# A change to a kernel

A Trainium2 kernel in raw Bass. Each change is traced through the code before it is run; then its result is given, and at the end why.

## The inputs

From the reference program:

~~~python
D_MODEL = 1024
BATCH = 1
SEQ = 128
DEPTH = 2
DEC_BATCH = 1
DEC_SEQ = 256
PAST_LEN = 128
GRID_W = 64
CHUNK = 128
Q_BLOCK = 128
SGU_GROUPS = 4
SGU_WIDTH = 256
MLA_HEADS = 4
MLA_Q_LORA = 256
MLA_KV_LORA = 128
MLA_NOPE = 64
MLA_ROPE = 32
MLA_V = 64
NA_HEADS = 4
NA_HEAD_DIM = 64
NA_WIN_ROWS = 8
NA_WIN_COLS = 16
DIFF_HEADS = 4
DIFF_QK_DIM = 64
DIFF_V_DIM = 2 * DIFF_QK_DIM
N_BRANCHES = 4
PEER_HEADS = 8
PEER_N_KEYS = 128
PEER_N_EXPERTS = PEER_N_KEYS * PEER_N_KEYS
PEER_KEY_DIM = 256
PEER_TOPK = 16
PEER_TOKEN_BLOCK = 128
ROPE_THETA = 10000.0
LN_EPS = 1e-6
NEG_BIG = -1e30
DEEPNORM_ALPHA = (2 * DEPTH) ** 0.25
DEEPNORM_BETA = (8 * DEPTH) ** -0.25
SPLITS = (SGU_WIDTH, SGU_WIDTH,
          MLA_Q_LORA, MLA_KV_LORA, MLA_ROPE,
          NA_HEADS * NA_HEAD_DIM, NA_HEADS * NA_HEAD_DIM, NA_HEADS * NA_HEAD_DIM,
          DIFF_HEADS * 2 * DIFF_QK_DIM, DIFF_HEADS * 2 * DIFF_QK_DIM, DIFF_HEADS * DIFF_V_DIM)
IN_WIDTH = sum(SPLITS)
~~~

The reference program's inputs, by name, type and shape:

~~~text
x_prompt: float32 [1, 128, 1024]
x_sample: float32 [1, 256, 1024]
cache_mla_ckv: float32 [1, 2, 128, 128]
cache_mla_krope: float32 [1, 2, 128, 32]
cache_na_k: float32 [1, 2, 128, 4, 64]
cache_na_v: float32 [1, 2, 128, 4, 64]
cache_diff_k: float32 [1, 2, 128, 4, 128]
cache_diff_v: float32 [1, 2, 128, 4, 128]
c: float32 [1, 1024]
c_ctx: float32 [1024]
w_mod: float32 [2, 1024, 6144]
b_mod: float32 [2, 6144]
w_in: float32 [2, 1024, 3232]
sgu_norm_g: float32 [2, 256]
sgu_w: float32 [2, 4, 128, 128]
sgu_b: float32 [2, 4, 128]
mla_q_norm_g: float32 [2, 256]
mla_w_uq: float32 [2, 256, 384]
mla_kv_norm_g: float32 [2, 128]
mla_w_ukv: float32 [2, 128, 512]
na_rpb: float32 [2, 4, 15, 31]
diff_lambda_q1: float32 [2, 64]
diff_lambda_k1: float32 [2, 64]
diff_lambda_q2: float32 [2, 64]
diff_lambda_k2: float32 [2, 64]
diff_norm_g: float32 [2, 128]
w_branch_a: float32 [2, 256, 1024]
w_branch_b: float32 [2, 256, 1024]
w_branch_c: float32 [2, 256, 1024]
w_branch_d: float32 [2, 512, 1024]
w_gate: float32 [2, 1024, 4096]
b_gate: float32 [2, 4096]
w_out: float32 [2, 1024, 1024]
ln1_g: float32 [2, 1024]
ln1_b: float32 [2, 1024]
peer_w_q: float32 [2, 1024, 2048]
peer_subkeys: float32 [2, 8, 2, 128, 128]
peer_u: float32 [2, 16384, 1024]
peer_v: float32 [2, 16384, 1024]
ln2_g: float32 [2, 1024]
ln2_b: float32 [2, 1024]
~~~

## The kernel

This version passes the check below. Parts that the changes do not touch are left out, as marked.

~~~python
from contextlib import ExitStack
import math
import numpy as np
import concourse.bass as bass
from concourse import mybir
F32 = mybir.dt.float32
I32 = mybir.dt.int32
U32 = mybir.dt.uint32
ALU = mybir.AluOpType
ACT = mybir.ActivationFunctionType
AX = mybir.AxisListType
P = 128
D = 1024
KD = D // P
DEPTH = 2
NT = 3
GRID_W = 64
EPS = 1e-6
ALPHA = (2 * DEPTH) ** 0.25
HEADS = 4
NOPE, ROPE, MV = 64, 32, 64
MQK = NOPE + ROPE
NA_D = 64
DQK, DV = 64, 128
PH, TOPK, NKEYS = 8, 16, 128
NEXP = NKEYS * NKEYS
KSEL = PH * TOPK
NEG_BIG = -1e30
LOWEST = -3.0e38
IN_W = 3232
AU, AV, CQ, CKV, KR, NQ, NK, NV, DQ, DK, DVO = 0, 256, 512, 768, 896, 928, 1184, 1440, 1696, 2208, 2720
C_CKV, C_KR, C_NK, C_NV, C_DK, C_DV, C_W = 0, 128, 160, 416, 672, 1184, 1696
OUT_A, OUT_B, OUT_C, OUT_D = 0, 256, 512, 768
R_SG, R_KVG, R_DG, R_LAM, R_L1G, R_W = 0, 256, 384, 512, 768, 2816
C_BM, C_BG, C_SB, C_QG, C_LI, C_LO, C_L2, COLS = 0, 48, 80, 84, 86, 88, 89, 105
K_ID, K_MA, K_IO, K_C16, K_S16, K_C32, K_S32, K_EPS, K_ON, K_W = 0, 128, 384, 400, 432, 464, 528, 592, 593, 594
W_SLOT = 4 * 512
W_RING = 3
TT_FIRST = [0, 3, 7, 11]
B_NQ, B_NK, B_DQ, B_DK, TT_BLOCKS = 3, 5, 7, 11, 15
TT_SRC = [[CQ, CQ + 128, CKV], [NQ, NQ + 128, NK, NK + 128],
          [DQ + 128 * i for i in range(4)], [DK + 128 * i for i in range(4)]]
TT_CACHE = {0: [(2, C_CKV)], 1: [(2, C_NK), (3, C_NK + 128)], 3: [(i, C_DK + 128 * i) for i in range(4)]}
BRANCH_K = [2, 2, 2, 4]
HEAD_LAG = 2
P_BUFS = 6
S_UQ, S_UKV, S_SW, S_W = 0, 768, 1280, 1792
STAGES = [(0, (1, 2)), (0, (0,)), (1, (1, 2)), (1, (0,))]
LATENT, CONTEXT = (0, 2), (1, 3)
EXPERT_TILES = [(0, 1), (0, 2), (0, 0), (1, 1), (1, 2), (1, 0)]
TILE_NO = {lt: n for n, lt in enumerate(EXPERT_TILES)}
PAIR = 2
STEPS = KSEL // PAIR
ALL_STEPS = STEPS * len(EXPERT_TILES)
ALL_EXPERTS = PAIR * ALL_STEPS
LAG_GELU, LAG_WTS, LAG_DIAG, LAG_SUM = 1, 2, 3, 4
V_LAG = 6
SMALL = 8
TIGHT = 2
U_SMALL, V_SMALL, U_MORE, V_MORE = 4, 7, 5, 3
RINGS = U_SMALL + V_SMALL
MORE_AT = 15232
SHARE = [4, 4, 2, 4, 4, 4]
def by_vector(e):
    k, every = e % KSEL, SHARE[e // KSEL]
    return k >= 8 and k % every == every - 1
SUM_NO, _sums = [], {True: 0, False: 0}
for _e in range(ALL_EXPERTS):
    SUM_NO.append(_sums[by_vector(_e)])
    _sums[by_vector(_e)] += 1
def sums_before(e, vector):
    return sum(by_vector(i) == vector for i in range(e))
def row_slots(small, more, first_small, first_more):
    slot, use, before, last = [], [], [], {}
    for e in range(ALL_EXPERTS):
        n, k = e // KSEL, e % KSEL
        names = [first_small + i for i in range(small)] + ([first_more + i for i in range(more)] if n != TIGHT else [])
        s = names[k % len(names)]
        slot.append(s)
        use.append(1 + sum(1 for x in slot[:-1] if x == s))
        before.append(last.get(s))
        last[s] = e
    return slot, use, before
U_SLOT, U_USE, U_BEFORE = row_slots(U_SMALL, U_MORE, 0, RINGS)
V_SLOT, V_USE, V_BEFORE = row_slots(V_SMALL, V_MORE, U_SMALL, RINGS + U_MORE)
M_BANKS = 6
HEAD_GROUPS = 2
HG = PH // HEAD_GROUPS
TOPK_PIECES = 15
BEST_PIECE = 11
def spread(ap, axis, n):
    shape = list(ap.shape)
    shape[axis] = n
    return ap.broadcast_to(shape)
def heads_of(m):
    return [(i, kind, h) for kind in "BCD" for i in range(len(STAGES[m][1])) for h in range(HEADS)]
def head_step(m, w):
    heads = heads_of(m)
    scores = [("s", m, w, n) for n in range(2 if heads[w][1] == "D" else 1)] if w < len(heads) else []
    pt = [("pt", m, w - HEAD_LAG)] if 0 <= w - HEAD_LAG < len(heads) else []
    o = [("o", m, w - HEAD_LAG - 1)] if w > HEAD_LAG else []
    return scores, pt + o
def branch_items(m, b):
    ot = [("ot", m, b, k) for k in range(BRANCH_K[b])]
    out = []
    for half in range(2):
        gates = [("gate", m, b, 4 * half + n) for n in range(4)]
        products = [("br", m, b, 4 * half + n) for n in range(4)]
        if half == 0:
            out += {0: ot, 3: gates + ot}.get(b, ot + gates) + products
        else:
            out += gates + products
    if b == 3:
        out[len(out) // 2:len(out) // 2] = [("ln1_rows", m)] + [("gb", m, q) for q in range(2)]
    return out
def gates_first(m):
    return [("gate", m, 0, n) for n in range(4)]
def middle_order(m):
    heads = heads_of(m)
    per = len(heads) // 3
    for w in range(len(heads) + HEAD_LAG + 1):
        p = min(w // per, 2)
        i = w - p * per
        scores, rest = head_step(m, w)
        if i == 0:
            wait = HEAD_LAG + 1 if p else 0
            steps = per if p < 2 else per + HEAD_LAG + 1
            late = [x for x in branch_items(m, p) if x not in gates_first(m)]
            share = [[] for _ in range(steps)]
            for n, x in enumerate(late):
                share[wait + n * (steps - wait) // len(late)].append(x)
        yield from scores
        yield from share[i]
        yield from rest
def mod_stage(l, j):
    return 0 if l == 0 and j < 10 else 1
def modt(l, j):
    return ("modt", mod_stage(l, j), j, l)
def mod_items(l, parts):
    out, parts = [], list(parts)
    for n, j in enumerate(parts):
        if 4 <= j < 10:
            out += [("macc", mod_stage(l, j), j, k, l) for k in range(2)] + [modt(l, j)]
        else:
            out += [("mod", mod_stage(l, j), j, l)] + ([modt(l, parts[n - 1])] if n else [])
    return out if 4 <= parts[-1] < 10 else out + [modt(l, parts[-1])]
def stage_items(m):
    l, tiles = STAGES[m]
    T = len(tiles)
    blocks = T + (m in LATENT)
    out = [("begin", m)]
    if m == 0:
        out += mod_items(0, range(4))
    out += [("hT", m, i, q) for i in range(T) for q in range(2)]
    for j in range(7):
        out += [("proj", m, j, i) for i in range(T)]
        if m == 0 and j < 6:
            out += mod_items(0, [4 + j])
        if m == 1:
            out += [mod_items(0, (10, 11)), mod_items(1, range(4)), mod_items(1, [4]), mod_items(1, [5]), mod_items(1, [6]),
                    mod_items(1, [7]), mod_items(1, [8])][j]
    out += [("norms", m)] + gates_first(m)
    out += [("sgu", m, i) for i in range(T)]
    out += [("tt", m, i, g) for i in range(blocks) for g in range(4) if i < T or g in TT_CACHE]
    out += [("mq", m, i) for i in range(T)]
    out += [("kv", m, b) for b in range(blocks)]
    out += [("mqt", m, i) for i in range(T)]
    out += [("mkt", m, b) for b in range(blocks)]
    out += list(middle_order(m)) + [("outs", m)] + branch_items(m, 3)
    out += [("mix", m, j, i) for j in range(2) for i in range(T)]
    for i in range(T):
        out += [("ln1", m, i)] + [("h2T", m, i, q) for q in range(2)]
    out += [("h2", m, i, q) for i in range(T) for q in range(2)]
    for c in range(16):
        out.append(("pq", m, c))
        if m == 1 and c in (3, 7):
            out += mod_items(1, [9] if c == 3 else (10, 11))
    out += [("ps", m, i, q) for i in range(T) for q in range(4)]
    out += [("topk", m, i, g, n) for i in range(T) for g in range(HEAD_GROUPS) for n in range(TOPK_PIECES)]
    return out
WORK = [x for m in range(len(STAGES)) for x in stage_items(m)]
PLACE = {x: n for n, x in enumerate(WORK)}
def cost(x):
    T = len(STAGES[x[1]][1])
    return {"mod": 7, "modt": 1, "macc": 6, "hT": 1, "proj": 7, "norms": 12 * T, "gate": 1.8 * T, "sgu": 1, "tt": 1,
            "mq": 2, "kv": 1, "mqt": 1, "mkt": 1, "s": 1.5, "pt": 1, "o": 1, "ot": 1, "br": 0.6 * T, "outs": 8, "gb": 1.5,
            "mix": 7, "ln1": 9, "h2T": 2, "h2": 1, "pq": 1.8 * T, "ps": 1, "topk": 2.5}.get(x[0], 0)
def deal(first, last, steps):
    total = sum(cost(x) for x in WORK[first:last])
    out, done, n = [], 0.0, first
    for i in range(len(steps)):
        while n < last and done < total * (i + 1) / len(steps):
            done += cost(WORK[n])
            n += 1
        out.append(n)
    return out
def schedule():
    at = [0] * (ALL_STEPS + LAG_SUM)
    begin = [PLACE[("begin", m)] for m in range(4)] + [len(WORK)]
    spare = 12
    for late, early, lo, hi in ((0, 2, 0, 2 * STEPS), (2, 4, 3 * STEPS, 5 * STEPS)):
        body = range(lo, hi - spare)
        for n, place in zip(body, deal(PLACE[("topk", late, 0, 1, 2)], begin[early], body)):
            at[n] = place
        for n in range(hi - spare, hi + LAG_SUM):
            at[n] = begin[early]
    body = range(2 * STEPS + LAG_SUM, 3 * STEPS)
    for n, place in zip(body, deal(begin[2], PLACE[("topk", 2, 0, 0, 0)], body)):
        at[n] = place
    for n in range(5 * STEPS + LAG_SUM, ALL_STEPS + LAG_SUM):
        at[n] = len(WORK)
    assert at == sorted(at)
    return at
def finish_items(n):
    return [("fsum", n)] + [("fg", n, q) for q in range(2)] + [("fin", n)] + [("fl", n, q) for q in range(4)]
def program():
    at, g, out = schedule(), 0, []
    for place in range(len(WORK) + 1):
        while g < len(at) and at[g] <= place:
            out.append(("step", g))
            if g >= STEPS and g % STEPS == LAG_SUM - 1:
                out += finish_items(g // STEPS - 1)
            g += 1
        out += WORK[place:place + 1]
    return out
PROGRAM = program()
EXPERT_WORK = ("step", "fsum", "fg", "fin", "fl")
FIXED_BY = {"proj": "a", "gate": "a", "sgu": "v", "mq": "v", "kv": "a", "mqt": "v", "mkt": "a", "pt": "a", "ot": "a",
# ... lines 229 to 243 left out
NO_PSUM = ("begin", "macc", "norms", "outs", "ln1_rows", "ln1", "topk", "step", "fsum", "fin")
ITEMS = [x for x in PROGRAM if x[0] not in NO_PSUM]
INDEX = {x: n for n, x in enumerate(ITEMS)}
EVAC_BY = [evacuator(x) for x in ITEMS]
EVAC_COUNT = []
# ... lines 249 to 252 left out
ROWS = [x[1:] for x in WORK if x[0] == "s"]
ROW_NO = {x: n for n, x in enumerate(ROWS)}
LOCAL = {x: n - ROW_NO[(x[0], 0, 0)] for n, x in enumerate(ROWS)}
D_HEADS = [x for x in ROWS if heads_of(x[0])[x[1]][1] == "D" and x[2] == 0]
C_HEADS = [x for x in ROWS if heads_of(x[0])[x[1]][1] == "C" and x[0] in LATENT]
SLOTS = []
# ... lines 259 to 278 left out
SLOT_OF = {s: n for n, s in enumerate(SLOTS)}
# ... lines 280 to 296 left out
PACK = ([("mod", j, k) for j in range(12) for k in range(2)] + [("in", j, k) for j in range(7) for k in range(2)] + [("small",)]
# ... lines 298 to 300 left out
PACK_OF = {s: n for n, s in enumerate(PACK)}
def slot_width(s):
    if s[0] == "small":
        return S_W
    if s[0] == "branch":
        return BRANCH_K[s[2]] * 512
    if s[0] == "in":
        return 4 * min(512, IN_W - 512 * s[2])
    return W_SLOT
# ... lines 310 to 315 left out
        def take(n):
            at[0] += n
            return at[0] - n
        def region(o, n):
            assert o + n <= words
            return work[:, o:o + n]
# ... lines 322 to 379 left out
M_WORDS = 25952
def build(nc, a, outs):
    with ExitStack() as ctx:
        def sb(name, words, dt=F32):
            return ctx.enter_context(nc.sbuf_tensor(name, [P, words], dt))
        def sem(name):
            return ctx.enter_context(nc.semaphore(name))
# ... lines 387 to 401 left out
        acc = sb("acc", D)
        wdiag = sb("wdiag", SMALL * P)[:, :].rearrange("p (j n) -> p j n", j=SMALL)
        dots = sb("dots", SMALL)
        acts = sb("acts", SMALL)
        wts = sb("wts", SMALL)
        ring = sb("ring", RINGS * D)
        psum = ctx.enter_context(nc.psum_tensor("psum", [P, 8, 512], F32))
# ... lines 409 to 411 left out
        VIEW = [by_size[len(tiles)] for _, tiles in STAGES]
        def row(s):
            return ring[:, s * D:(s + 1) * D] if s < RINGS else work[:, MORE_AT + (s - RINGS) * D:MORE_AT + (s - RINGS + 1) * D]
        def h2_of(t):
            return h2a[:, :] if t == 0 else by_size[2].h2[:, t - 1, :]
# ... lines 417 to 430 left out
        got = [sem(f"got{i}") for i in range(RINGS + U_MORE + V_MORE)]
        dots_ready, gelu_ready, wts_ready, diags_made, rows_added, rows_acc = (
            sem(n) for n in ("dots_ready", "gelu_ready", "wts_ready", "diags_made", "rows_added", "rows_acc"))
        sums_ready, sums_free = sem("sums_ready"), sem("sums_free")
        def bank(name):
            return psum[:, INDEX[name] % M_BANKS, :]
        def full(eng, name):
            eng.wait_ge(psum_full, INDEX[name] + 1)
        def evacuated(eng, name):
            n = INDEX[name]
            eng.wait_ge({"v": dve_evac, "a": act_evac, "p": probs_ready}[EVAC_BY[n]], probs_count(name) if EVAC_BY[n] == "p" else EVAC_COUNT[n])
        def probs_count(name):
            return ROW_NO[name[1:]] + 1
        def all_evacuated(eng, names_):
            for who in "va":
                last = [n for n in names_ if EVAC_BY[INDEX[n]] == who]
                if last:
                    evacuated(eng, max(last, key=lambda n: INDEX[n]))
        def key_blocks(m):
            return list(range(VIEW[m].blocks))
        with nc.Block() as block:
# ... lines 452 to 478 left out
            def _(pe):
                pe.wait_ge(setup_loaded, 16 * 7)
                pe.wait_ge(silu_done, 1)
                def slot(s, k):
                    n = SLOT_OF[s]
                    pe.wait_ge(w_ready[n % W_RING], 16 * (n // W_RING + 1))
                    base, width = n % W_RING * W_SLOT, slot_width(s)
                    return wring[:, base:base + width].rearrange("p (k n) -> p k n", k=k)
                def room(name):
                    if INDEX[name] >= M_BANKS:
                        evacuated(pe, ITEMS[INDEX[name] - M_BANKS])
                    return bank(name)
                def expert_step(g):
                    p = g - LAG_SUM
                    if p < 0:
                        return
                    for e in range(PAIR * p, PAIR * (p + 1)):
                        if by_vector(e):
                            continue
                        if e % KSEL == 0 and e:
                            pe.wait_ge(sums_free, e // KSEL)
                        pe.wait_ge(got[V_SLOT[e]], 16 * V_USE[e])
                        pe.wait_ge(diags_made, SUM_NO[e] + 1)
                        for q in range(2):
                            last = nc.tensor.matmul(psum[:, 6 + q, :], wdiag[:, SUM_NO[e] % SMALL, :], row(V_SLOT[e])[:, 512 * q:512 * (q + 1)],
                                                    start=(e % KSEL == 0), stop=False)
                        last.then_inc(rows_added, 1)
                def expert_work(it):
# ... lines 507 to 509 left out
                    elif kind == "fsum":
                        pe.wait_ge(rows_acc, sums_before(KSEL * (n + 1), True))
                        for q in range(2):
                            last = nc.tensor.matmul(psum[:, 6 + q, :], ident, acc[:, 512 * q:512 * (q + 1)], start=False, stop=True)
                        last.then_inc(sums_ready, 1)
                    elif kind in ("fg", "fl"):
# ... lines 516 to 521 left out
                        for k in range(4):
                            col = modT[l][:, 40 + 4 * q + k, c:c + 1] if kind == "fg" else cols[:, l, C_L2 + 4 * q + k:C_L2 + 4 * q + k + 1]
                            last = nc.tensor.matmul(out[:, k * P:(k + 1) * P], spread(col, 1, P), ident, start=True, stop=True)
                        last.then_inc(psum_full, 1)
                for it in PROGRAM:
# ... lines 527 to 532 left out
                    T, N = v.T, v.N
# ... lines 534 to 541 left out
                    elif kind == "modt":
# ... lines 543 to 548 left out
                        for n in range(4):
                            if j < 4 or j >= 10:
                                last = nc.tensor.transpose(out[:, 2 * n:2 * n + 2], v.modacc[0:2, j % 2, n * P:(n + 1) * P], ident[0:2, 0:2])
                            else:
                                for c in range(2):
                                    last = nc.tensor.matmul(out[:, 2 * n + c:2 * n + c + 1], v.modacc[:, c, n * P:(n + 1) * P],
                                                            ones, start=True, stop=True)
                        last.then_inc(psum_full, 1)
                    elif kind in ("hT", "h2T"):
# ... lines 558 to 612 left out
                    elif kind == "gb":
# ... lines 614 to 618 left out
                        for k in range(4):
                            last = nc.tensor.matmul(out[:, k * P:(k + 1) * P], spread(modT[l][:, 16 + 4 * q + k, c:c + 1], 1, P), ident,
                                                    start=True, stop=True)
                        last.then_inc(psum_full, 1)
                    elif kind == "sgu":
# ... lines 624 to 627 left out
                        for g in range(4):
                            last = nc.tensor.matmul(out[:, g * 64:(g + 1) * 64], small[:, S_SW + g * P:S_SW + (g + 1) * P],
                                                    v.proj[:, i, AV + 64 * g:AV + 64 * (g + 1)], start=True, stop=True)
                        last.then_inc(psum_full, 1)
                    elif kind == "tt":
# ... lines 633 to 650 left out
                    elif kind == "kv":
# ... lines 652 to 654 left out
                        nc.tensor.matmul(out, v.TT[:, 2, b * P:(b + 1) * P], small[:, S_UKV:S_UKV + 512],
                                         start=True, stop=True).then_inc(psum_full, 1)
                    elif kind == "mqt":
                        i = it[2]
# ... lines 659 to 671 left out
                    elif kind == "s":
# ... lines 673 to 684 left out
                        else:
                            lo = 64 * n
                            q, k = v.TT[lo:lo + 64, B_DQ + h, i * P:(i + 1) * P], v.TT[lo:lo + 64, B_DK + h, 0:nk]
                        nc.tensor.matmul(out[:, 0:nk], q, k, start=True, stop=True).then_inc(psum_full, 1)
                    elif kind == "pt":
                        w = it[2]
# ... lines 691 to 751 left out
                    elif kind == "ps":
# ... lines 753 to 757 left out
                        for n in range(4):
                            c = 4 * q + n
                            last = nc.tensor.matmul(out[:, n * P:(n + 1) * P], v.qT[:, c, i * P:(i + 1) * P], sub[:, c, :], start=True, stop=True)
                        last.then_inc(psum_full, 1)
            @block.scalar
            def _(act):
                act.wait_ge(setup_loaded, 16 * 7)
                nc.scalar.activation(silu, silu, ACT.Silu).then_inc(silu_done, 1)
                def taken(ins):
                    return ins.then_inc(act_evac, 1)
                sq, psq = [0], [0]
                def square_roots(width, scale):
                    sq[0] += 1
                    act.wait_ge(sq_in, sq[0])
                    nc.scalar.activation(stat[:, 16:16 + width], stat[:, 0:width], ACT.Sqrt,
                                         bias=consts[:, K_EPS:K_EPS + 1], scale=scale).then_inc(sq_out, 1)
                def expert_step(g):
                    p = g - LAG_GELU
                    if 0 <= p < ALL_STEPS:
                        act.wait_ge(dots_ready, PAIR * (p + 1))
                        s = PAIR * p % SMALL
                        nc.scalar.activation(acts[:, s:s + PAIR], dots[:, s:s + PAIR], ACT.Gelu).then_inc(gelu_ready, 1)
                    p = g - LAG_DIAG
                    if 0 <= p < ALL_STEPS:
                        act.wait_ge(wts_ready, p + 1)
                        for e in range(PAIR * p, PAIR * (p + 1)):
                            if by_vector(e):
                                continue
                            d = SUM_NO[e]
                            if d >= SMALL:
                                act.wait_ge(rows_added, d - SMALL + 1)
                            nc.scalar.activation(wdiag[:, d % SMALL, :], ident, ACT.Identity, scale=wts[:, e % SMALL:e % SMALL + 1])\
                                .then_inc(diags_made, 1)
                def expert_work(it):
# ... lines 792 to 804 left out
                def shift_scale(it, sh, sc):
                    kind, m, i, q = it
                    l, tiles = STAGES[m]
                    c = min(tiles[0], 1)
                    full(act, it)
                    if m in LATENT:
                        evacuated(act, modt(l, 3 if kind == "hT" else 9))
                    for k in range(4):
                        n = 4 * q + k
                        last = nc.scalar.activation(VIEW[m].hT[:, n, i * P:(i + 1) * P], bank(it)[:, k * P:(k + 1) * P], ACT.Identity,
                                                    bias=modT[l][:, sh + n, c:c + 1], scale=modT[l][:, sc + n, c:c + 1])
                    taken(last)
                for it in PROGRAM:
# ... lines 818 to 823 left out
                    T, N = v.T, v.N
# ... lines 825 to 837 left out
                        full(act, it)
                        if it[3]:
                            full(act, modt(it[3], 9))
                        taken(nc.scalar.copy(v.modacc[0:2, it[2] % 2, :], bank(it)[0:2, :]))
                    elif kind == "modt" and it[2] >= 10:
                        full(act, it)
                        j = it[2]
                        l_ = it[3]
                        for n in range(4):
                            last = nc.scalar.activation(modT[l_][:, 4 * j + n, :], bank(it)[:, 2 * n:2 * n + 2], ACT.Identity,
                                                        bias=cols[:, l_, C_BM + 4 * j + n:C_BM + 4 * j + n + 1])
                        taken(last)
                    elif kind == "proj":
                        j, i = it[2:]
                        width = min(512, IN_W - 512 * j)
                        full(act, it)
                        taken(nc.scalar.activation(v.proj[:, i, 512 * j:512 * j + width], bank(it)[:, 0:width], ACT.Gelu if j == 0 else ACT.Copy))
                    elif kind == "norms":
                        square_roots(3 * T, 1.0)
                        if m in LATENT:
                            act.wait_ge(lam_in, l + 1)
                            nc.scalar.activation(stat[:, 48:50], stat[:, 46:48], ACT.Exp).then_inc(lam_out, 1)
                        else:
                            act.wait_ge(new_ready, l + 1)
                            for n, (c, width) in enumerate([(CKV, 128), (KR, 32), (NK, 256), (NV, 256), (DK, 512), (DVO, 512)]):
                                act.dma_start(outs[2 + n][l], v.proj[:, 0, c:c + width]).then_inc(stored, 16)
                    elif kind == "gate":
                        b, n = it[2:]
                        i = 8 * b + n
                        full(act, it)
                        if i >= 12:
                            act.wait_ge(merge_done, 24 * m + i - 11)
                        elif i >= 4:
                            evacuated(act, ("br", m, 0, i - 4))
                        elif i == 0:
                            act.wait_ge(cols_ready, DEPTH)
                            if m in LATENT:
                                evacuated(act, modt(l, 9))
                        taken(nc.scalar.activation(v.sg[:, n % 4, :], bank(it)[:, 0:N], ACT.Tanh, scale=0.5,
                                                   bias=cols[:, l, C_BG + i:C_BG + i + 1]))
                    elif kind == "tt" and it[3]:
                        i, g = it[2:]
                        full(act, it)
                        lo = 2 if (i == T and g == 1) else 0
                        b0 = TT_FIRST[g]
                        taken(nc.scalar.copy(v.TT[:, b0 + lo:b0 + 4, i * P:(i + 1) * P],
                                             bank(it)[:, lo * P:512].rearrange("p (b n) -> p b n", n=P)))
                    elif kind == "kv":
                        b = it[2]
                        full(act, it)
                        src = bank(it).rearrange("p (h n) -> p h n", h=HEADS)
                        nc.scalar.copy(v.KB[:, b, :, 0:NOPE], src[:, :, 0:NOPE])
                        taken(nc.scalar.copy(v.VB[:, b, :].rearrange("p (h n) -> p h n", h=HEADS), src[:, :, NOPE:NOPE + MV]))
                    elif kind == "mkt":
                        b = it[2]
                        full(act, it)
                        taken(nc.scalar.copy(v.MKT[0:MQK, :, b * P:(b + 1) * P], bank(it)[0:MQK, :].rearrange("p (h n) -> p h n", h=HEADS)))
                    elif kind == "s":
                        w, n = it[2:]
                        i, what, h = heads_of(m)[w]
                        nk = P * v.blocks
                        r, rr = LOCAL[(m, w, n)], ROW_NO[(m, w, n)]
                        if r >= P_BUFS:
                            full(act, ("pt",) + ROWS[rr - P_BUFS][0:2])
                        act.wait_ge(negmax_ready, rr + 1)
                        if what == "C" and m in LATENT:
                            src, scale = v.nbs[:, C_HEADS.index((m, w, 0)) % 2, 0:nk], 1.0
                        else:
                            src, scale = bank(it)[:, 0:nk], (MQK if what == "B" else 64) ** -0.5
                        nc.scalar.activation(v.PB[r % P_BUFS][:, 0:nk], src, ACT.Exp, bias=stat[:, 64 + r:65 + r], scale=scale,
                                             accum_out=stat[:, 112 + r:113 + r]).then_inc(probs_ready, 1)
                    elif kind == "pt":
                        w = it[2]
                        full(act, it)
                        if w >= 2:
                            full(act, ("o", m, w - 2))
                        taken(nc.scalar.copy(v.PT[w % 2], bank(it)[:, 0:P * v.blocks].rearrange("p (b n) -> p b n", n=P)))
                    elif kind == "ot":
                        b, n = it[2:]
                        full(act, it)
                        if n == 0 and b >= 2:
                            full(act, ("o", m, HEADS * T * b - 1))
                        taken(nc.scalar.copy(v.outT[b][:, n, :], bank(it)[:, 0:N]))
                    elif kind == "outs":
                        square_roots(T * HEADS, 1.0 / DV)
                    elif kind == "ln1_rows":
                        full(act, ("ot", m, 3, 3))
                        act.dma_start(v.ln1, a["rows"][l:l + 1, R_L1G:R_W].broadcast_to([P, 2 * D])).then_inc(ln1_in, 16)
                    elif kind == "gb":
                        full(act, it)
                        taken(nc.scalar.mul(v.gains[:, it[2] * 512:(it[2] + 1) * 512], bank(it), 0.5))
                    elif kind == "ln1":
                        square_roots(1, 1.0)
                        square_roots(1, 1.0)
                    elif kind == "h2" and it[3] == 0:
                        full(act, it)
                        taken(nc.scalar.copy(h2_of(tiles[it[2]])[:, 0:512], bank(it)))
                    elif kind == "pq" and it[2] % 2 == 0:
                        full(act, it)
                        taken(nc.scalar.copy(v.qT[:, it[2], :], bank(it)[:, 0:N]))
                    elif kind == "ps" and it[3] % 2 == 0:
                        i, q = it[2:]
                        full(act, it)
                        taken(nc.scalar.copy(v.S[i][:, 4 * q:4 * q + 4, :], bank(it).rearrange("p (c n) -> p c n", n=P)))
                    elif kind == "topk" and it[4] == BEST_PIECE:
                        t = tiles[it[2]]
                        act.wait_ge(best_ready, HEAD_GROUPS * TILE_NO[(l, t)] + it[3] + 1)
                        gt = gates[:, t * KSEL + it[3] * HG * TOPK:t * KSEL + (it[3] + 1) * HG * TOPK]
                        nc.scalar.activation(gt, gt, ACT.Exp).then_inc(gate_exp, 1)
            @block.vector
            def _(dve):
                dve.wait_ge(setup_loaded, 16 * 7)
                steps = [0]
                def step(ins):
                    steps[0] += 1
                    ins.then_inc(dve_step, 1)
                def sync():
                    dve.wait_ge(dve_step, steps[0])
                def link(ins):
                    step(ins)
                    sync()
                def taken(ins):
                    return ins.then_inc(dve_evac, 1)
                sq, psq = [0], [0]
                def roots(width):
                    sync()
                    sq[0] += 1
                    dve.sem_inc(sq_in, 1)
                    dve.wait_ge(sq_out, sq[0])
                    link(nc.vector.reciprocal(stat[:, 32:32 + width], stat[:, 16:16 + width]))
                bn = stat[:, 160:256]
                def mean_var(slot_, src, width):
                    nb = (width + 511) // 512
                    part = bn[:, 12 * (slot_ % 3):12 * (slot_ % 3) + 6 * nb]
                    for i in range(nb):
                        step(nc.vector.bn_stats(part[:, 6 * i:6 * i + 6], src[:, i * (width // nb):(i + 1) * (width // nb)]))
                    sync()
                    link(nc.vector.bn_aggr(bn[:, 36 + 2 * slot_:38 + 2 * slot_], part))
                    step(nc.vector.tensor_copy(stat[:, slot_:slot_ + 1], bn[:, 37 + 2 * slot_:38 + 2 * slot_]))
                def expert_step(g):
                    if g < ALL_STEPS:
                        l, t = EXPERT_TILES[g // STEPS]
                        if g % STEPS == 0:
                            m = [n for n, (l_, ts) in enumerate(STAGES) if l_ == l and t in ts][0]
                            evacuated(dve, ("h2", m, STAGES[m][1].index(t), 0))
                            evacuated(dve, ("h2", m, STAGES[m][1].index(t), 1))
                        for e in range(PAIR * g, PAIR * (g + 1)):
                            u = row(U_SLOT[e])
                            dve.wait_ge(got[U_SLOT[e]], 16 * U_USE[e])
                            nc.vector.tensor_tensor_reduce(u, u, h2_of(t), 1.0, 0.0, ALU.mult, ALU.add,
                                                           dots[:, e % SMALL:e % SMALL + 1]).then_inc(dots_ready, 1)
                    p = g - LAG_WTS
                    if 0 <= p < ALL_STEPS:
                        e = PAIR * p
                        s, tk = e % SMALL, EXPERT_TILES[e // KSEL][1] * KSEL + e % KSEL
                        dve.wait_ge(gelu_ready, p + 1)
                        if e >= SMALL:
                            dve.wait_ge(diags_made, sums_before(e - SMALL + PAIR, False))
                        nc.vector.tensor_tensor(wts[:, s:s + PAIR], acts[:, s:s + PAIR], gates[:, tk:tk + PAIR], ALU.mult).then_inc(wts_ready, 1)
                        for e in range(PAIR * p, PAIR * (p + 1)):
                            if by_vector(e):
                                add_row(e)
                def add_row(e):
                    n, w, v_row = e // KSEL, wts[:, e % SMALL:e % SMALL + 1], row(V_SLOT[e])
                    dve.wait_ge(wts_ready, e // PAIR + 1)
                    dve.wait_ge(got[V_SLOT[e]], 16 * V_USE[e])
                    if SUM_NO[e] == sums_before(KSEL * n, True):
                        if n:
                            dve.wait_ge(sums_ready, n)
                        ins = nc.vector.tensor_scalar(acc[:, :], v_row, w, None, ALU.mult)
                    else:
                        dve.wait_ge(rows_acc, SUM_NO[e])
                        ins = nc.vector.scalar_tensor_tensor(out=acc[:, :], in0=v_row, scalar=w, in1=acc[:, :], op0=ALU.mult, op1=ALU.add)
                    ins.then_inc(rows_acc, 1)
                def expert_work(it):
                    kind, n = it[0:2]
                    if kind == "step":
                        expert_step(n)
                        return
                    l, t = EXPERT_TILES[n]
                    xt = x[:, t, :]
                    if kind == "fg":
                        q = it[2]
                        if q == 0:
                            dve.wait_ge(sums_ready, n + 1)
                        evacuated(dve, it)
                        link(nc.vector.tensor_tensor(psum[:, 6 + q, :], psum[:, 6 + q, :], acc[:, 512 * q:512 * (q + 1)], ALU.mult))
                        xs = x[:, t, 512 * q:512 * (q + 1)]
                        link(nc.vector.scalar_tensor_tensor(out=xs, in0=xs, scalar=ALPHA, in1=psum[:, 6 + q, :], op0=ALU.mult, op1=ALU.add))
                        if q:
                            dve.sem_inc(sums_free, 1)
                    elif kind == "fin":
                        for i in range(2):
                            step(nc.vector.bn_stats(pstat[:, 8 + 6 * i:14 + 6 * i], xt[:, 512 * i:512 * (i + 1)]))
                        sync()
                        link(nc.vector.bn_aggr(pstat[:, 20:22], pstat[:, 8:20]))
                        link(nc.vector.tensor_copy(pstat[:, 0:1], pstat[:, 21:22]))
                        psq[0] += 1
                        dve.sem_inc(psq_in, 1)
                        dve.wait_ge(psq_out, psq[0])
                        link(nc.vector.reciprocal(pstat[:, 2:3], pstat[:, 1:2]))
                    elif kind == "fl":
                        q = it[2] % 2
                        xs = xt[:, 512 * q:512 * (q + 1)]
                        full(dve, it)
                        if it[2] < 2:
                            ins = nc.vector.scalar_tensor_tensor(out=xs, in0=xs, scalar=pstat[:, 20:21], in1=bank(it), op0=ALU.subtract, op1=ALU.mult)
                        else:
                            evacuated(dve, ("fl", n, q))
                            ins = nc.vector.scalar_tensor_tensor(out=xs, in0=xs, scalar=pstat[:, 2:3], in1=bank(it), op0=ALU.mult, op1=ALU.add)
                        taken(ins)
                        if it[2] == 3:
                            evacuated(dve, it)
                            dve.sem_inc(x_ready, 1)
                def normalised(m, i, k):
                    nc.vector.tensor_scalar(VIEW[m].xn[:, i, :], x[:, STAGES[m][1][i], :], bn[:, 36 + 2 * k:37 + 2 * k], stat[:, 32 + k:33 + k],
                                            ALU.subtract, ALU.mult).then_inc(xn_ready, 1)
                def shift_scale(it, sh, sc):
                    kind, m, i, q = it
                    l, tiles = STAGES[m]
                    c = min(tiles[0], 1)
                    full(dve, it)
                    if m in LATENT:
                        evacuated(dve, modt(l, 3 if kind == "hT" else 9))
                    for k in range(4):
                        n = 4 + k
                        last = nc.vector.tensor_scalar(VIEW[m].hT[:, n, i * P:(i + 1) * P], bank(it)[:, k * P:(k + 1) * P],
                                                       modT[l][:, sc + n, c:c + 1], modT[l][:, sh + n, c:c + 1], ALU.mult, ALU.add)
                    taken(last)
                def mod_products(m, j, half, l):
                    v = VIEW[m]
                    if half == 0:
                        full(dve, modt(l, j - 1))
                    n = SLOT_OF[("mod", m, l, j, half)]
                    dve.wait_ge(w_ready[n % W_RING], 16 * (n // W_RING + 1))
                    w = wring[:, n % W_RING * W_SLOT:(n % W_RING + 1) * W_SLOT].rearrange("p (k n) -> p k n", k=4)
                    for k in range(4):
                        for c in range(2):
                            s_ = silu[:, 4 * half + k, c:c + 1]
                            if half == 0 and k == 0:
                                ins = nc.vector.tensor_scalar(v.modacc[:, c, :], w[:, k, :], s_, None, ALU.mult)
                            else:
                                dve.wait_ge(dve_step, steps[0] - 1)
                                ins = nc.vector.scalar_tensor_tensor(out=v.modacc[:, c, :], in0=w[:, k, :], scalar=s_,
                                                                     in1=v.modacc[:, c, :], op0=ALU.mult, op1=ALU.add)
                            step(ins)
                    if half == 1:
                        sync()
                        dve.sem_inc(macc_ready, 1)
                def rotate(dst, src, t, groups, half, kc, ks, hold):
                    cs = spread(consts[:, kc + (t - 1) * half:kc + t * half].unsqueeze(1), 1, groups)
                    sn = spread(consts[:, ks + (t - 1) * half:ks + t * half].unsqueeze(1), 1, groups)
                    x1, x2 = src[:, :, 0:half], src[:, :, half:2 * half]
                    bufs = [hold[:, i * groups * half:(i + 1) * groups * half].rearrange("p (g n) -> p g n", g=groups) for i in range(4)]
                    for b_, (u, w) in zip(bufs, [(x1, cs), (x2, sn), (x2, cs), (x1, sn)]):
                        step(nc.vector.tensor_tensor(b_, u, w, ALU.mult))
                    sync()
                    step(nc.vector.tensor_tensor(dst[:, :, 0:half], bufs[0], bufs[1], ALU.subtract))
                    return nc.vector.tensor_tensor(dst[:, :, half:2 * half], bufs[2], bufs[3], ALU.add)
                def norms(m):
                    v, (l, tiles) = VIEW[m], STAGES[m]
                    T = v.T
                    all_evacuated(dve, [("proj", m, j, i) for j in range(7) for i in range(T)])
                    for i in range(T):
                        mean_var(i, v.proj[:, i, AV:AV + 256], 256)
                        for n_, (c, width) in enumerate([(CQ, 256), (CKV, 128)]):
                            n = T + T * n_ + i
                            mean_var(n, v.proj[:, i, c:c + width], width)
                            sync()
                            link(nc.vector.scalar_tensor_tensor(out=stat[:, n:n + 1], in0=bn[:, 36 + 2 * n:37 + 2 * n],
                                                                scalar=bn[:, 36 + 2 * n:37 + 2 * n],
                                                                in1=bn[:, 37 + 2 * n:38 + 2 * n], op0=ALU.mult, op1=ALU.add))
                    roots(3 * T)
                    if m in LATENT:
                        dve.wait_ge(rows_in, 16 * (l + 1))
                    for i in range(T):
                        av = v.proj[:, i, AV:AV + 256]
                        step(nc.vector.tensor_scalar(av, av, bn[:, 36 + 2 * i:37 + 2 * i], stat[:, 32 + i:33 + i], ALU.subtract, ALU.mult))
                        cq = v.proj[:, i, CQ:CQ + 256]
                        step(nc.vector.tensor_scalar(cq, cq, stat[:, 32 + T + i:33 + T + i], None, ALU.mult))
                        ck = v.proj[:, i, CKV:CKV + P]
                        step(nc.vector.scalar_tensor_tensor(out=ck, in0=ck, scalar=stat[:, 32 + 2 * T + i:33 + 2 * T + i],
                                                            in1=rows[:, R_KVG:R_KVG + P], op0=ALU.mult, op1=ALU.mult))
                    sync()
                    for i in range(T):
                        av = v.proj[:, i, AV:AV + 256]
                        step(nc.vector.tensor_tensor(av, av, rows[:, R_SG:R_SG + 256], ALU.mult))
                    sync()
                    if m not in LATENT:
                        dve.sem_inc(new_ready, 1)
                    else:
                        for i, t in enumerate(tiles):
                            qk = v.proj[:, i, DQ:DQ + 1024].rearrange("p (g n) -> p g n", g=16)
                            link(rotate(qk, qk, t, 16, 32, K_C32, K_S32, v.hold))
                            kr = v.proj[:, i, KR:KR + 32].rearrange("p (g n) -> p g n", g=1)
                            link(rotate(kr, kr, t, 1, 16, K_C16, K_S16, v.hold))
                    dve.sem_inc(norms_ready, 1)
                    if m in LATENT:
                        for i in range(2):
                            q1 = rows[:, R_LAM + 128 * i:R_LAM + 128 * i + 64]
                            k1 = rows[:, R_LAM + 128 * i + 64:R_LAM + 128 * i + 128]
                            step(nc.vector.tensor_tensor(q1, q1, k1, ALU.mult))
# ... lines 1140 to 1147 left out
                def ln1(m, i):
                    v, (l, tiles) = VIEW[m], STAGES[m]
                    xt = x[:, tiles[i], :]
                    if i == 0:
                        dve.wait_ge(ln1_in, 16 * (m + 1))
                    mean_var(0, xt, D)
                    roots(1)
                    link(nc.vector.scalar_tensor_tensor(out=xt, in0=xt, scalar=bn[:, 36:37], in1=v.ln1[:, 0:D], op0=ALU.subtract, op1=ALU.mult))
                    link(nc.vector.scalar_tensor_tensor(out=xt, in0=xt, scalar=stat[:, 32:33], in1=v.ln1[:, D:2 * D], op0=ALU.mult, op1=ALU.add))
                    mean_var(0, xt, D)
                    roots(1)
                    normalised(m, i, 0)
# ... lines 1160 to 1236 left out
                for it in PROGRAM:
# ... lines 1238 to 1243 left out
                    T, N = v.T, v.N
# ... lines 1245 to 1316 left out
                    elif kind == "s":
# ... lines 1318 to 1323 left out
                        if what == "C" and m in LATENT:
# ... lines 1325 to 1331 left out
                            evacuated(dve, it)
                            nc.vector.tensor_reduce(nm, v.nbs[:, c % 2, :], AX.X, ALU.max, negate=True).then_inc(negmax_ready, 1)
                        else:
                            link(nc.vector.tensor_reduce(nm, bank(it)[:, 0:nk], AX.X, ALU.max, negate=True))
                            nc.vector.tensor_scalar(nm, nm, (MQK if what == "B" else 64) ** -0.5, None, ALU.mult).then_inc(negmax_ready, 1)
                    elif kind == "pt":
# ... lines 1338 to 1417 left out
            def _(pool):
                pool.wait_ge(setup_loaded, 16 * 7)
                def ask(table, e, slot):
                    at = EXPERT_TILES[e // KSEL][1] * KSEL + e % KSEL
                    index = bass.IndirectOffsetOnAxis(ap=experts[:, at:at + 1], axis=0)
                    pool.indirect_dma_start(row(slot), None, a[table], index).then_inc(got[slot], 16)
                def ask_v(e):
                    b = V_BEFORE[e]
                    if b is not None:
                        pool.wait_ge(rows_acc if by_vector(b) else rows_added, SUM_NO[b] + 1)
                    ask("peer_v", e, V_SLOT[e])
                v_next = 0
# ... lines 1430 to 1444 left out
_OUTS = [(1, 128, 1024), (1, 256, 1024), (2, 128, 128), (2, 128, 32), (2, 128, 256), (2, 128, 256), (2, 128, 512), (2, 128, 512)]
_SHAPES = [(1, 128, 1024), (1, 256, 1024), (1, 2, 128, 128), (1, 2, 128, 32), (1, 2, 128, 4, 64), (1, 2, 128, 4, 64),
           (1, 2, 128, 4, 128), (1, 2, 128, 4, 128)]
def shape_constants():
# ... lines 1449 to 1454 left out
    c[:, K_MA:K_MA + 256] = np.tile(np.where(inside, 0.0, NEG_BIG), (2, 4))
# ... lines 1456 to 1469 left out
    def put(key, block):
        pack[:, PACK_OF[key], :, 0:block.shape[-1]] = block
    def rows_of(w, col, width, k0, nk):
        block = w[:, k0 * P:(k0 + nk) * P, col:col + width].reshape(DEPTH, nk, P, width)
        return block.transpose(0, 2, 1, 3).reshape(DEPTH, P, nk * width)
# ... lines 1475 to 1512 left out
def kernel(**inputs):
    import concourse.bacc as _bacc
    from concourse.bass_utils import run_bass_kernel_spmd as _run
    nc = _bacc.Bacc("TRN2", target_bir_lowering=False, num_devices=1)
    arrays = {f"in_{n}": w for n, w in layouts({k: np.asarray(w) for k, w in inputs.items()}).items()}
    a = {n[3:]: nc.dram_tensor(n, w.shape, F32, kind="ExternalInput").ap() for n, w in arrays.items()}
    outs = [nc.dram_tensor(f"out_{i}", s, F32, kind="ExternalOutput").ap() for i, s in enumerate(_OUTS)]
    build(nc, a, outs)
    r = _run(nc, [arrays], core_ids=[0])
    return tuple(r.results[0][f"out_{i}"].reshape(s) for i, s in enumerate(_SHAPES))
~~~

## The check

Each version is built for the chip and then run in the instruction-level simulator with its race detector on. The run must end, and the outputs must be finite and agree with the reference within bounds. A version can fail by a data race, a semaphore race, a deadlock, NaN or inf, wrong values, a read of memory that it has not written, or a refusal by the build. The simulator fills memory that was never written with NaN and refuses most reads of bytes that still belong to an earlier tile. The race detector takes semaphore waits and drains, with what follows from them, as order. Queue order serves between TensorE's matmuls and transposes, except in the row-tile case below; on another engine it does not order a compute instruction's write after an earlier compute instruction's read, whatever the distance. It also counts as data races, when nothing orders them, two engines on one PSUM bank and 32-partition quadrant, reads included; two matmuls from different row tiles of one tiling mode into one bank and quadrant; and two Pool instructions in which different Q7 cores both read or both write the same 16 partitions, the cores being counted from each operand's start partition. A wait on an engine's compute instruction covers its earlier compute instructions. Most reads of SBUF or PSUM bytes last written under another tensor's name are refused, padding included.

## Change 1, to the kernel above

~~~diff
--- before.py
+++ after.py
@@ -60,10 +60,10 @@
 U_SMALL, V_SMALL, U_MORE, V_MORE = 4, 7, 5, 3
 RINGS = U_SMALL + V_SMALL
 MORE_AT = 15232
-SHARE = [4, 4, 2, 4, 4, 4]
+SHARE = [4, 4, 1, 4, 4, 4]
 def by_vector(e):
     k, every = e % KSEL, SHARE[e // KSEL]
-    return k >= 8 and k % every == every - 1
+    return k >= 2 * LAG_SUM and k % every == every - 1
 SUM_NO, _sums = [], {True: 0, False: 0}
 for _e in range(ALL_EXPERTS):
     SUM_NO.append(_sums[by_vector(_e)])
@@ -993,7 +993,11 @@
                         dve.wait_ge(gelu_ready, p + 1)
                         if e >= SMALL:
                             dve.wait_ge(diags_made, sums_before(e - SMALL + PAIR, False))
+                        if e >= SMALL and sums_before(e - SMALL + PAIR, True):
+                            dve.wait_ge(rows_acc, sums_before(e - SMALL + PAIR, True))
                         nc.vector.tensor_tensor(wts[:, s:s + PAIR], acts[:, s:s + PAIR], gates[:, tk:tk + PAIR], ALU.mult).then_inc(wts_ready, 1)
+                    p = g - LAG_SUM
+                    if 0 <= p < ALL_STEPS:
                         for e in range(PAIR * p, PAIR * (p + 1)):
                             if by_vector(e):
                                 add_row(e)
~~~

### Trace

1. Hunks in order.
 - `SHARE[2]` goes from 2 to 1, which touches tile 2 (e 256..383): `SUM_NO`, the rows_acc, rows_added and diags_made counts, and acc.
 - `k >= 8` becomes `k >= 2 * LAG_SUM`.
 - A rows_acc wait is added before the wts write.
 - `add_row` moves from pair g-2 to pair g-4 on Vector; it touches acc, the V rows and wts.

2. The threshold: `LAG_SUM` is 4, so 2*4 = 8 and nothing changes. With every = 1, `k % 1 == 0` always holds, so in tile 2 k 0..7 stay on TensorE and 120 rows go to Vector. `start=(e % KSEL == 0)` still occurs at e=256, so bank 6/7 accumulation opens properly and `fsum` closes it.

3. Could wts be overwritten while a delayed add_row still needs it? At g=10, p=8 and e=16, so slots 0,1 are rewritten; they held e=8,9. `sums_before(10, True)` counts vector rows through e=9, and there are none yet. In tile 2 at g=140, p=138 and e=276: rows through 269 (pair 134) were added at step 138. The wait `dve.wait_ge(rows_acc, ...)` names work already issued on Vector, so it orders the write after the read without stalling on the future. ACT's reads are covered by the diags_made wait.

4. Are acts and dots still protected? wts for pair p reads acts at step p+2. Gelu of pair p+4 waits for dots_ready from step p+4, which covers Vector's earlier instructions. Dots of pair p+4 follow the gelu_ready wait of step p+2. Both close.

5. The acc chain and the finish: tile 2's last pair is 191, now added at g=195, and `g % STEPS == LAG_SUM - 1` puts the finish items right after step 195. `fsum` waits for `sums_before(384, True)`, already issued by then. Tile 3's first vector row is k=11 (pair 197), added at step 201 after the finish, behind `sums_ready`. In tile 2 consecutive rows 264, 265 each wait on rows_acc = SUM_NO. Acc is ordered.

6. V-row reuse: `ask_v` waits for rows_acc of SUM_NO[b]+1 when b is a vector row, so no row is overwritten early. The later add_row delays that release, however. Vector releases b only in step b//2+4, after it has waited for the U rows of that same step, up to e = 2*(b//2+4)+1.

7. Can Pool wait for a release that needs a U row Pool has not yet requested? Within tile 2 there are 7 V slots, so V(e') has b = e'-7. With b even the release needs U up to b+9 = e'+2. With `V_LAG = 6`, V(e') comes about six experts behind U, so e'+2 is already requested. In the ten-slot tiles b is older. Tile 1 to 2: e'=259 has slot 3, b=251, which needs U 259. Those close.

8. Tile 2 to 3: tile 2 ends with k=126 in slot 126%7 = 0 and k=127 in slot 1. Tile 3's k=0 (e'=384) uses slot 0, so b=382, a distance of 2. Now `by_vector(382)` is True; before, 126%2 = 0 made it a TensorE row. add_row(382) is pair 191, run at step 195, where Vector first waits for `got[U_SLOT[e]]` of e=390 and 391. V(384) therefore needs U(391), which is e'+7.

9. Pool's loop is partly left out (after `v_next = 0`). `V_LAG = 6` read as experts puts V(384) beside U(390), before U(391). Read as pairs (12 experts), the old code would stall in tile 2: U(e) needs dots(e-4), behind add_row of e-9, while V would have reached only e-13. So experts it is. If the loop instead emptied V before a new tile, V(383) with b=376 would need step 192 and U(384,385), also unrequested.

10. Under either reading Pool waits at `pool.wait_ge(rows_acc ...)` for Vector, while Vector waits for a U row queued behind that wait on Pool. Only a loop lagging by seven would escape. Previously 382 needed only the wts of step 193, hence U up to 387, plus TensorE's and ACT's own progress.

11. Weighing: the wts, dots, acts and acc orders hold, and operands remain legal because the instructions are the same. The leading fault is the cycle at the tile 2/3 boundary, met on every schedule if the lag is six experts. The hidden Pool loop leaves some doubt. A hang is forecast.

Verdict before the run: it deadlocks (chance of passing: 30 in 100).

### Result

The version deadlocked.

~~~text
DeadlockException: Deadlock detected!
simulate(): machine quiescent with 18 timeline(s) still parked — deadlock:
  Core 0: PL waits for DVE, DVE waits for PL.
  Core 0: PL is stuck at I-23483 (RegisterMove, just before kernel.py:1427): rows_acc (Sem161) is 172 and must be >= 173. DVE I-17371 (TensorScalarPtr, kernel.py:1014) would add 1, but comes 7 instructions after I-17361, where DVE is stuck; 97 more instructions would add to it.
  Core 0: DVE is stuck at I-17361 (CustomDveAnt, kernel.py:987): got0 (Sem137) is 992 and must be >= 1008. PL I-23489 (DMACopy, kernel.py:1427) would add 16, but comes 4 instructions after I-23483, where PL is stuck; 44 more instructions would add to it.
  Core 0: SP is stuck at I-471
~~~

## Trying a fix

Step 9's drained-tile alternative is the fault: `rows_acc` 173 is expert 376, awaited by V(383); `got0` 1008 is the 63rd use of slot 0, U(384), queued behind it. Vector needs `add_row` ahead of its U waits, which also shortens step 8's cycle. The message is cut at SP.

~~~diff
--- before.py
+++ after.py
@@ -976,4 +976,9 @@
                     step(nc.vector.tensor_copy(stat[:, slot_:slot_ + 1], bn[:, 37 + 2 * slot_:38 + 2 * slot_]))
                 def expert_step(g):
+                    p = g - LAG_SUM
+                    if 0 <= p < ALL_STEPS:
+                        for e in range(PAIR * p, PAIR * (p + 1)):
+                            if by_vector(e):
+                                add_row(e)
                     if g < ALL_STEPS:
                         l, t = EXPERT_TILES[g // STEPS]
@@ -997,9 +1002,4 @@
                             dve.wait_ge(rows_acc, sums_before(e - SMALL + PAIR, True))
                         nc.vector.tensor_tensor(wts[:, s:s + PAIR], acts[:, s:s + PAIR], gates[:, tk:tk + PAIR], ALU.mult).then_inc(wts_ready, 1)
-                    p = g - LAG_SUM
-                    if 0 <= p < ALL_STEPS:
-                        for e in range(PAIR * p, PAIR * (p + 1)):
-                            if by_vector(e):
-                                add_row(e)
                 def add_row(e):
                     n, w, v_row = e // KSEL, wts[:, e % SMALL:e % SMALL + 1], row(V_SLOT[e])
~~~

At step 192, row 376 is added before the wait for U(384), so V(383) is released. V(384) then needs row 382 at step 195, hence U only through 389, which a lag of six has requested. Within tile 2, V(e) needs U through e at most. Counts, the `wts` order and the finish after step 195 stay. The risk is a left-out wait at a stage boundary or a race the hang hid; a pass is likely. Chance of passing: 87 in 100.

The patched version passed the check.

The pass confirms that adding row 376 before the waits of step 192 cures the hang; the patched version was not run on a chip. Order is swapped, not added, so the dots of a step now follow its row sums; the rest of the change stays. The forecast's "which a lag of six has requested" guessed at Pool's left-out loop. The try's "Vector needs `add_row` ahead of its U waits" is too strong: at a lag of three pairs, row 376 would be added at step 191, behind U waits only to 383, which would also release V(383).

## Why change 1 failed

The rule comes from the code's waits: in an in-order stream, what frees a slot may not stand behind a wait for something the producer issues only after it gets that slot. In the passing kernel 376 was a TensorE row (120 % 2 = 0), whose wts came at step 190, which needs U only to 381. The Trainium skill's hang-debugging page lists unsatisfiable semaphore waits, so a chip would likely hang too.

The trace in hindsight. Step 6 found the mechanism: the release of b comes after Vector's U waits of step b//2+4. The pair that hung is the alternative of step 9. The leading pair of step 8, V(384) on 382, was not reached; the patched version adds 382 before the U waits of step 195.

Step 7 is false for e' = 383: "so e'+2 is already requested". Row 385 was not, and Pool was still before U(384). Its "e'=259 has slot 3" gives the name index; V_SLOT is 7, with b = 251 unchanged. Step 8's slots 0 and 1 are name indices too (V_SLOT 4 and 5).

Step 5 is false for row 264: as tile 2's first Vector row it takes the `sums_ready` branch of `add_row`, and only from 265 on does a row of that tile wait on rows_acc = SUM_NO. Its conclusion that acc is ordered stands.

Step 10's "Only a loop lagging by seven would escape" is false: at V(384) a longer fixed lag would serve as well, and a loop that lags by seven but issues V(383) before U(384), as Pool does here, still hangs at V(383).

Step 9 guessed at the left-out Pool loop. The result settles its order at V(383) and U(384).

To carry over. When a consumer that frees ring slots is delayed in an in-order stream, list the waits placed before it in its new step, and check, at tile boundaries too, whether the producer can issue what those waits need before it needs the freed slot.
